# Encoder block with self-attention, gated mixing, cross-attention and mixture of experts

A Trainium2 kernel in Tile, and a series of changes to it. Each change is traced through the code, then its result is given.

Most float32 operands are split into a high and a low float32r part, and `mm3` forms a product of two such operands on TensorE from three matmuls into a PSUM bank. The class `Weights`, with its instance `W`, streams weights in order: a DMA fills a raw tile, `pump` converts one half at a time with ScalarE plus VectorE or GpSimd, and `done` returns a half's slot and pumps again. The attention loop over `sl` pipelines scores, normalisation, transposes and the value product, while `run_fill` interleaves projection units from the generator `fill`. Each unit is followed by one `tick`, which emits the delayed steps queued by `later`. PSUM tags `F`, `T`, `S` and `O` have two banks each, and Tile orders accesses and slot reuse from the order of the code.

## The inputs

The reference program's inputs, by name, type and shape:

~~~text
x: float32 [1, 512, 1024]
mem: float32 [1, 256, 1024]
g_mix: float32 [1, 1024]
w_in: float32 [1, 1024, 3840]
g_q: float32 [1, 64]
g_k: float32 [1, 64]
w_att_out: float32 [1, 512, 1024]
sgu_ln_g: float32 [1, 512]
sgu_ln_b: float32 [1, 512]
w_s: float32 [1, 4, 128, 128]
b_s: float32 [1, 4, 128]
w_sgu_out: float32 [1, 512, 1024]
w_out: float32 [1, 1024, 1024]
g_cross: float32 [1, 1024]
g_mem: float32 [1, 1024]
w_cq: float32 [1, 1024, 512]
w_ckv: float32 [1, 1024, 1024]
w_co: float32 [1, 512, 1024]
g_moe: float32 [1, 1024]
w_rg: float32 [1, 1024, 4]
b_rg: float32 [1, 4]
w_re: float32 [1, 1024, 16]
b_re: float32 [1, 16]
w_gate: float32 [1, 16, 1024, 512]
w_up: float32 [1, 16, 1024, 512]
w_down: float32 [1, 16, 512, 1024]
g_final: float32 [1024]
~~~

## The kernel

This version passes the check below. Parts that the changes do not touch are left out, as marked.

~~~python
from contextlib import ExitStack
import concourse.bass as bass
import concourse.tile as tile
from concourse import mybir
from concourse._compat import with_exitstack
from concourse.masks import make_identity
F32 = mybir.dt.float32
F32R = mybir.dt.float32r
BF16 = mybir.dt.bfloat16
I32 = mybir.dt.int32
U32 = mybir.dt.uint32
AF = mybir.ActivationFunctionType
ALU = mybir.AluOpType
AX = mybir.AxisListType
PSUM = bass.MemoryType.PSUM
DRAM = bass.MemoryType.DRAM
P = 128
D = 1024
S = 512
NT = S // P
KT = D // P
EPS = 1e-6
NE = 16
NM = 256
BIGI = 65536.0
NCH = 6
POOLJ = 3
RSQ_MAGIC = float(0x5F3759DF - 2 ** 31)
FILL_RATE = 1.4
NR3 = 6
NR4 = 3
NTH = 6
NPP = 3
@with_exitstack
def encoder(ctx, tc, x, mem, wf, we, wr, br, gv, gcol, gqk, rope, lngb, wsT, bs, out):
    nc = tc.nc
    V, A, G, T = nc.vector, nc.scalar, nc.gpsimd, nc.tensor
    L, R = "left", "right"
    def pool(name, bufs=1, **kw):
        return tc.tile_pool(name=name, bufs=bufs, **kw)
    const = ctx.enter_context(pool("const", side=L))
    sm = ctx.enter_context(pool("small", bufs=3, side=L))
    wpool = ctx.enter_context(pool("w", side=L))
    ps_ = ctx.enter_context(pool("ps", bufs=2, space=PSUM))
# ... lines 45 to 47 left out
    def bank(tag, name, shape=(P, 512), dt=F32):
        return ps_.tile(list(shape), dt, tag=tag, name=name)
    def bcast(dst, src, n, off=0):
        G.dma_start(dst, bass.AP(tensor=src.tensor, offset=src.offset + off, ap=[[0, P], [1, n]]))
    def halves(src, k):
        v = src.rearrange("p (k c) -> p k c", k=k // 2)
        return [v[:, i] for i in range(k // 2)]
    class Weights:
        def __init__(self):
            self.order, self.raw_free, self.hl_free = [], [], []
            self.raw, self.ready, self.slots = {}, {}, {}
            self.nd = self.ncv = 0
        def add_raw(self, pl, n, tag):
            self.raw_free += [(pl, f"{tag}{i}") for i in range(n)]
        def add_hl(self, pl, n, tag):
            self.hl_free += [(pl, f"{tag}{i}") for i in range(n)]
        def issue(self, n=99):
            while self.nd < len(self.order) and self.raw_free and n > 0:
                n -= 1
                pl, tag = self.raw_free.pop(0)
                src, name, k, onpool = self.order[self.nd]
                r = pl.tile([P, 2048], F32, tag=tag, name=f"r_{name}")
                nc.sync.dma_start(r, src)
                self.raw[self.nd] = (r, (pl, tag))
                self.nd += 1
        def pump(self, n=1):
            for _ in range(n):
# ... lines 75 to 79 left out
                r, slot = self.raw[c]
                pl, tag = self.hl_free.pop(0)
                h = pl.tile([P, 1024], F32R, tag="h" + tag, name=f"h{i}_{name}")
                l = pl.tile([P, 1024], F32R, tag="l" + tag, name=f"l{i}_{name}")
                rr = r[:, i * 1024:(i + 1) * 1024]
                A.activation(h, rr, AF.Copy)
                (G if onpool else V).tensor_tensor(l, rr, h, op=ALU.subtract)
                self.ready[c, i] = list(zip(halves(h, k), halves(l, k)))
                self.slots[c, i] = (pl, tag)
# ... lines 89 to 93 left out
        def half(self, c, i):
            while (c, i) not in self.ready:
                n0 = self.ncv
                self.pump()
                assert self.ncv > n0, (c, i, self.order[c][1])
            return self.ready[c, i]
        def chunk(self, c):
            return self.half(c, 0) + self.half(c, 1)
        def done(self, c, i, n=1):
            self.hl_free.append(self.slots.pop((c, i)))
            del self.ready[c, i]
            self.pump(n)
        def done2(self, c, n=1):
            self.done(c, 0, n)
            self.done(c, 1, n)
    W = Weights()
    cid = {}
# ... lines 111 to 119 left out
    def add_e(e, js):
        for j in js:
            cid[e, j] = len(W.order)
            W.order.append((we[e, j], f"e{e}_{j}", 4, j == POOLJ))
# ... lines 124 to 133 left out
    hTH = hpool.tile([P, KT, S], F32R, name="hTH")
    hTL = hpool.tile([P, KT, S], F32R, name="hTL")
    mg_s = ExitStack()
    mg = mg_s.enter_context(pool("mg", side=L))
    at_s = ExitStack()
    at = at_s.enter_context(pool("att", side=R))
    def ct(tag, shape, name, dt=F32):
        return at.tile(shape, dt, tag=tag, bufs={"c": 4, "d": 4, "pr": 3}[tag], name=name)
    xts = [ct("d", [P, D], f"xt{t}") for t in range(NT)]
    nc.sync.dma_start(xts[0], xv[:, 0, :])
    gmix = at.tile([P, D], F32, tag="uT", name="gmix")
# ... lines 145 to 150 left out
    identf = const.tile([P, P], F32, name="identf")
    make_identity(nc, identf)
    identr = const.tile([P, P], F32R, name="identr")
    V.tensor_copy(identr, identf)
    def split(dst_h, dst_l, src):
        A.activation(dst_h, src, AF.Copy)
        V.tensor_tensor(dst_l, src, dst_h, op=ALU.subtract)
    def mm3(ps, terms, first=True, last=True):
        n = len(terms)
        for i, ((ah, al), (bh, bl)) in enumerate(terms):
            T.matmul(ps, ah, bh, start=first and i == 0, stop=False)
            T.matmul(ps, ah, bl, start=False, stop=False)
            T.matmul(ps, al, bh, start=False, stop=last and i == n - 1)
    def rsqrt_core(v0, n, name):
        v1 = sm.tile([P, n], F32, tag=f"rsv{n}", name=f"v1_{name}")
        y = sm.tile([P, n], F32, tag=f"rsy{n}", name=f"y_{name}")
        t = sm.tile([P, n], F32, tag=f"rst{n}", name=f"t_{name}")
        p = sm.tile([P, n], F32, tag=f"rsp{n}", name=f"p_{name}")
        def sq(v):
            if n == 1:
                V.tensor_scalar(t, y, y, v, op0=ALU.mult, op1=ALU.mult)
            else:
                V.tensor_tensor(t, y, y, op=ALU.mult)
                V.tensor_tensor(t, t, v, op=ALU.mult)
        V.tensor_scalar(y.bitcast(I32), v0.bitcast(I32), -0.5, RSQ_MAGIC, op0=ALU.mult, op1=ALU.add)
        V.tensor_scalar(v1, v0, 9.0 / 64.0, None, op0=ALU.mult)
        sq(v0)
        V.scalar_tensor_tensor(p, t, -10.0 / 3.0, t, op0=ALU.add, op1=ALU.mult)
# ... lines 179 to 183 left out
    def rsqrt(src, mul, add, n, name):
        v0 = sm.tile([P, n], F32, tag=f"rsu{n}", name=f"v0_{name}")
        V.tensor_scalar(v0, src, mul * RS0, add * RS0, op0=ALU.mult, op1=ALU.add)
        return rsqrt_core(v0, n, name)
    def rms_scale(src, junk, name):
        ss = sm.tile([P, 1], F32, tag="ss", name=f"ss_{name}")
        A.activation(junk, src, AF.Square, accum_out=ss)
        return rsqrt(ss, 1.0 / D, EPS, 1, name)
    def tr4(src, g, name):
        pt = bank("T", f"pt{g}_{name}", (P, 4, P))
        for k in range(4):
            T.transpose(pt[:, k, :], src[:, (g + k) * P:(g + k + 1) * P], identf)
        return pt
    def transposed(src, dh, dl, t, name):
        for g in range(0, KT, 4):
            pt = tr4(src, g, name)
            split(dh[:, g:g + 4, t * P:(t + 1) * P], dl[:, g:g + 4, t * P:(t + 1) * P], pt)
    tabs = at.tile([P, 2, NT, 64], F32, tag="th", bufs=NTH, name="tabs")
    G.dma_start(tabs, rope)
    gqks = at.tile([P, 4, 64], F32, tag="th", bufs=NTH, name="gqks")
    bcast(gqks.rearrange("p a c -> p (a c)"), gqk, 256)
    rtab = [at.tile([P, 2, NT, 64], F32, tag="th", bufs=NTH, name=f"rtab{i}") for i in range(2)]
    def rope_tables():
        for i in range(4):
            G.tensor_tensor(rtab[i // 2][:, i % 2], tabs[:, i % 2], gqks[:, i:i + 1, :].to_broadcast([P, NT, 64]), op=ALU.mult)
    qst = mg.tile([P, 8, S], F32R, tag="m1", name="qst")
    kst = mg.tile([P, 2, 3, S], F32R, tag="m2", name="kst")
    def rope_mul(src, nh, t, i0, name):
        cc, sn = rtab[i0 // 2][:, 0], rtab[i0 // 2][:, 1]
        if nh == 2:
            o, u = (at.tile([P, nh, 64], F32, tag=f"k{i}", name=f"r{i}_{name}") for i in range(2))
        else:
            o, u = ct("pr", [P, nh, 64], f"ro_{name}"), ct("pr", [P, nh, 64], f"ru_{name}")
        V.tensor_tensor(o, src, cc[:, t:t + 1, :].to_broadcast([P, nh, 64]), op=ALU.mult)
        V.tensor_tensor(u[:, :, 0:32], src[:, :, 32:64], sn[:, t:t + 1, 0:32].to_broadcast([P, nh, 32]), op=ALU.mult)
        V.tensor_tensor(u[:, :, 32:64], src[:, :, 0:32], sn[:, t:t + 1, 32:64].to_broadcast([P, nh, 32]), op=ALU.mult)
        return o, u
    def hsl(t, k):
        return hTH[:, k, t * P:(t + 1) * P], hTL[:, k, t * P:(t + 1) * P]
    def norm(t):
        jk = ct("c", [P, D], f"jk{t}")
        rs = rms_scale(xts[t], jk, f"x{t}")
        V.scalar_tensor_tensor(jk, xts[t], rs, gmix, op0=ALU.mult, op1=ALU.mult)
        return jk
    qp, kc, khl, qhl, qsc = {}, {}, {}, {}, {}
    def kv(t):
        w = W.chunk(cid["kv"])
        ps = bank("F", f"kv{t}")
        mm3(ps[:, :256], [(hsl(t, k), w[k]) for k in range(KT)])
        kc[t] = at.tile([P, P], F32, tag="pp", bufs=NPP, name=f"kc{t}")
        A.activation(kc[t], ps[:, 0:128], AF.Copy)
        split(kst[:, :, 2, t * P:t * P + 64], kst[:, :, 2, t * P + 64:(t + 1) * P],
              ps[:, 128:256].rearrange("p (g c) -> p g c", g=2))
    def q(t):
        w = W.chunk(cid["q0"]) + W.chunk(cid["q1"])
        qp[t] = bank("OS"[t // 2], f"q{t}")
        mm3(qp[t], [(hsl(t, k), w[k]) for k in range(KT)])
    def qkchain(t):
        k3 = kc[t].rearrange("p (h c) -> p h c", c=64)
        q3 = qp[t].rearrange("p (h c) -> p h c", c=64)
        jk = at.tile([P, 2, 64], F32, tag="hjk", name=f"hjk{t}")
        A.activation(jk, k3, AF.Square)
        jq = ct("c", [P, 8, 64], f"hjq{t}")
        A.activation(jq, q3, AF.Square)
        s = sm.tile([P, 10], F32, tag="hs", name=f"hs{t}")
# ... lines 249 to 253 left out
        v0 = sm.tile([P, 10], F32, tag="rsu10", name=f"v0_h{t}")
        V.tensor_scalar(v0[:, 0:8], s[:, 0:8], RS0, 64.0 * EPS * RS0, op0=ALU.mult, op1=ALU.add)
        V.tensor_scalar(v0[:, 8:10], s[:, 8:10], RS0 / 64.0, EPS * RS0, op0=ALU.mult, op1=ALU.add)
        V.tensor_tensor(ko, ko, ku, op=ALU.add)
        r = rsqrt_core(v0, 10, f"h{t}")
        qsc[t] = const.tile([P, 8], F32, name=f"qsc{t}")
        V.tensor_copy(qsc[t], r[:, 0:8])
        V.tensor_tensor(ko, ko, r[:, 8:10, None].to_broadcast([P, 2, 64]), op=ALU.mult)
        kb = at.tile([P, 2, 2, 2, 64], F32R, tag="th", bufs=NTH, name=f"kb{t}")
        kh, kl = kb[:, 0], kb[:, 1]
        krb = ko[:, :, None, :].to_broadcast([P, 2, 2, 64])
        V.tensor_copy(kh, krb)
        V.tensor_tensor(kl, krb, kh, op=ALU.subtract)
        khl[t] = (kh, kl)
        o = ct("d", [P, 8, 2, 64], f"qhl{t}", F32R)
        split(o[:, :, 0], o[:, :, 1], qo)
        qhl[t] = o
    def ktr(t):
        pk = bank("T", f"pk{t}", (P, 4, P), F32R)
        for g in range(2):
            for a in range(2):
                T.transpose(pk[:, 2 * a + g, :], khl[t][a][:, g].rearrange("p a c -> p (a c)"), identr)
        A.activation(kst[:, :, 0:2, t * P:(t + 1) * P], pk.rearrange("p (a g) c -> p g a c", a=2), AF.Copy)
    def qtr(t):
        for g in range(0, 8, 4):
            pq = bank("T", f"pq{t}_{g}", (P, 4, P), F32R)
            for h in range(4):
                T.transpose(pq[:, h, :], qhl[t][:, g + h].rearrange("p a c -> p (a c)"), identr)
            A.activation(qst[:, g:g + 4, t * P:(t + 1) * P], pq, AF.Copy)
    jks = {0: norm(0)}
    transposed(jks[0], hTH, hTL, 0, "x0")
# ... lines 285 to 304 left out
    uT = at.tile([P, 4, S], F32, tag="uT", name="uT")
    vgs = {}
    lnt = {}
    def ln_consts():
        lnt["lg"] = ct("d", [P, 2, S], "lg")
        bcast(lnt["lg"].rearrange("p a c -> p (a c)"), lngb, 2 * S)
        lnt["bw"] = ct("d", [P, 2, 4, P], "bw")
        bcast(lnt["bw"][:, 0].rearrange("p a c -> p (a c)"), bs, 512)
        G.dma_start(lnt["bw"][:, 1], wsT)
    pend = []
    clk = [0]
    def later(n, fn):
        pend.append((clk[0] + n, fn))
    def tick(flush=False):
        clk[0] += 1
        while True:
            due = [p for p in pend if flush or p[0] <= clk[0]]
            if not due:
                return
            for p in due:
                pend.remove(p)
            for p in due:
                p[1]()
    C_G = 0.7978845608028654 * 0.044715
    def gelu2(dst, ps, name, after=None):
        w = ct("pr", [P, dst.shape[-1]], f"gl_{name}")
        def st4():
            V.scalar_tensor_tensor(dst, w, 1.0, dst, op0=ALU.add, op1=ALU.mult)
            if after:
                later(1, after)
        def st3():
            A.activation(w, w, AF.Tanh, scale=C_G)
            later(1, st4)
        def st2():
            V.scalar_tensor_tensor(w, w, 1.0 / 0.044715, dst, op0=ALU.add, op1=ALU.mult)
            later(1, st3)
        def st1():
            A.activation(dst, ps, AF.Copy)
            A.activation(w, ps, AF.Square)
            later(1, st2)
        later(1, st1)
    def su_units():
        for c in range(2):
            ch = cid[f"su{c}"]
            for cc in range(2):
                ps = bank("F", f"su{c}_{cc}")
                for i in range(4):
                    w = W.half(ch, i // 2)
                    mm3(ps, [((w[(2 * i + k) % 4][0][:, cc * P:(cc + 1) * P], w[(2 * i + k) % 4][1][:, cc * P:(cc + 1) * P]),
                              (hTH[:, 2 * i + k], hTL[:, 2 * i + k])) for k in range(2)], first=i == 0, last=i == 3)
                    if cc and i % 2:
                        W.done(ch, i // 2)
                    if i == 3:
                        gelu2(uT[:, 2 * c + cc], ps, f"u{c}{cc}")
                    yield
    def sv_units():
        ln_consts()
        for j in range(2):
            vgs[j] = ct("d", [P, 2, S], f"vg{j}")
        for c in range(2):
            ch = cid[f"sv{c}"]
            for t in range(NT):
                ps = bank("F", f"sv{c}_{t}")
                for i in range(2):
                    w = W.half(ch, i)
                    mm3(ps[:, :256], [(hsl(t, 4 * i + k), w[k]) for k in range(4)], first=i == 0, last=i == 1)
                    if t == NT - 1:
                        W.done(ch, i)
                    if i:
                        gelu2(vgs[t // 2][:, t % 2, c * 256:(c + 1) * 256], ps[:, :256], f"v{c}{t}",
                              (lambda t=t: ln(t)) if c else None)
                    yield
    mv = at.tile([P, NT, 2], F32, name="mv")
    def ln(t):
        st = sm.tile([P, 6], F32, tag="bst", name=f"bst{t}")
        V.bn_stats(st, vgs[t // 2][:, t % 2])
        V.bn_aggr(mv[:, t], st)
        if t == NT - 1:
            later(1, ln_scale)
    def ln_scale():
        rs = rsqrt(mv[:, :, 1], 1.0, 4.0 * EPS, NT, "ln")
        for t in range(NT):
            later(1 + 2 * t, lambda t=t: ln_apply(t, rs))
    def ln_apply(t, rs):
        vg = vgs[t // 2][:, t % 2]
        V.tensor_scalar(vg, vg, mv[:, t, 0:1], rs[:, t:t + 1], op0=ALU.subtract, op1=ALU.mult)
        G.tensor_tensor(vg, vg, lnt["lg"][:, 0], op=ALU.mult)
        G.tensor_tensor(vg, vg, lnt["lg"][:, 1], op=ALU.add)
        later(4, lambda: vm(t))
    def vm(t):
        vg = vgs[t // 2][:, t % 2]
        pm = bank("F", f"vm{t}")
        for g in range(4):
            T.matmul(pm[:, g * P:(g + 1) * P], vg[:, g * P:(g + 1) * P], lnt["bw"][:, 1, g], start=True, stop=True)
        def fin():
            tm = ct("pr", [P, 4, P], f"tm{t}")
            V.tensor_tensor(tm, pm.rearrange("p (g c) -> p g c", g=4), lnt["bw"][:, 0], op=ALU.add)
            us = uT[:, :, t * P:(t + 1) * P]
            V.scalar_tensor_tensor(us, tm, 0.5, us, op0=ALU.mult, op1=ALU.mult)
        later(1, fin)
    oT = at.tile([P, 4, S], F32, name="oT")
    sst, ptt = {}, {}
    def s_unit(u):
        h, t = divmod(u, NT)
        ps = bank("S", f"s{u}")
        qs = qst[:, h, t * P:(t + 1) * P]
        T.matmul(ps, qs, kst[:, h // 4, 0, :], start=True, stop=False)
        T.matmul(ps, qs, kst[:, h // 4, 1, :], start=False, stop=True)
        mx = sm.tile([P, 1], F32, tag="mx", name=f"mx{u}")
        V.tensor_reduce(mx, ps, axis=AX.X, op=ALU.max)
        nm = sm.tile([P, 1], F32, tag="nm", name=f"nm{u}")
        V.tensor_scalar(nm, mx, qsc[t][:, h:h + 1], -1.0, op0=ALU.mult, op1=ALU.mult)
        sx = sm.tile([P, 1], F32, tag="sx", name=f"sx{u}")
        pr = at.tile([P, S], F32, tag="pp", bufs=NPP, name=f"p{u}")
        A.activation(pr, ps, AF.Exp, bias=nm, scale=qsc[t][:, h:h + 1], accum_out=sx)
        sst[u] = (pr, sx)
    def n_unit(u):
        pr, sx = sst[u]
        rx = sm.tile([P, 1], F32, tag="rx", name=f"rx{u}")
        V.reciprocal(rx, sx)
        V.tensor_scalar(pr, pr, rx, None, op0=ALU.mult)
    def t_unit(u):
        j, tt = divmod(u, 2)
        if tt == 0:
            ptt[j] = (ct("c", [P, 4, 256], f"pth{j}", F32R), ct("c", [P, 4, 256], f"ptl{j}", F32R))
        pt = tr4(sst[u][0], 0, f"p{u}")
        s_ = slice(tt * P, (tt + 1) * P)
        A.activation(ptt[j][0][:, :, s_], pt, AF.Copy)
        lun[u] = (ptt[j][1][:, :, s_], pt, ptt[j][0][:, :, s_])
    lun = {}
    def l_unit(u):
        l_, pt, h_ = lun.pop(u)
        V.tensor_tensor(l_, pt, h_, op=ALU.subtract)
    def pv_unit(j):
        h, hf = divmod(j, 2)
        po = bank("O", f"po{j}")
        for kt in range(4):
            vv = kst[:, h // 4, 2, kt * P:(kt + 1) * P]
            T.matmul(po[:, :256], vv, ptt[j][0][:, kt], start=kt == 0, stop=False)
            T.matmul(po[:, :256], vv, ptt[j][1][:, kt], start=False, stop=kt == 3)
        ou = at.tile([64, 256], F32, tag="ou", bufs=1, name=f"ou{j}")
        A.activation(ou, po[64:128, :256], AF.Copy)
        r0 = (h % 2) * 64
        V.tensor_tensor(oT[r0:r0 + 64, h // 2, hf * 256:(hf + 1) * 256], po[0:64, :256], ou, op=ALU.add)
    gates = {}
    hS = [(hTH[:, k], hTL[:, k]) for k in range(KT)]
    def gate_units(cts):
        for ct_ in cts:
            ch = cid[f"{'ab'[ct_ % 2]}{ct_ // 2}"]
            for gi in range(2):
                w = W.half(ch, gi)
                ps = bank("F", f"g{gi}_{ct_}")
                for i in range(4):
                    mm3(ps, [(w[2 * i + k], hS[2 * i + k]) for k in range(2)], first=i == 0, last=i == 3)
                    if i == 3:
                        W.done(ch, gi)
                        th = at.tile([P, S], F32, tag="th", bufs=NTH, name=f"th{gi}_{ct_}")
                        gates[ct_, gi] = th
                        later(1, lambda th=th, ps=ps: A.activation(th, ps, AF.Tanh, scale=0.5))
                    yield
    def chain(*gs):
        for g in gs:
            yield from g
    NU = 8 * NT
    fill = chain(su_units(), sv_units(), gate_units(range(3)))
    nf = 0
    def run_fill(target):
        nonlocal nf
        while nf < target:
            nf += 1
            next(fill, None)
            tick()
    run_fill(1)
    ktr(2)
    qtr(2)
    qkchain(NT - 1)
    run_fill(6)
    ktr(3)
    qtr(3)
    nf0 = nf
    for sl in range(NU + 6):
        if sl < NU:
            s_unit(sl)
        if 1 <= sl <= NU:
            n_unit(sl - 1)
        if 3 <= sl < NU + 3:
            l_unit(sl - 3)
        if sl >= 5 and sl % 2 and (sl - 5) // 2 < NU // 2:
            pv_unit((sl - 5) // 2)
        run_fill(nf0 + int((sl + 1) * FILL_RATE))
        if 2 <= sl < NU + 2:
            t_unit(sl - 2)
    for _ in fill:
        tick()
    tick(True)
    def pairsplit(tag, src, i, name):
        h_ = ct(tag, [P, 2, S], f"{name}h{i}", F32R)
        l_ = ct(tag, [P, 2, S], f"{name}l{i}", F32R)
        split(h_, l_, src[:, 2 * i:2 * i + 2])
        return [(h_[:, k], l_[:, k]) for k in range(2)]
    mgH = mg.tile([P, KT, S], F32R, tag="m1", name="mgH")
    mgL = mg.tile([P, KT, S], F32R, tag="m2", name="mgL")
    hS = [(hTH[:, k], hTL[:, k]) for k in range(KT)]
    def yproj(cp, j, gi, src):
        ct_ = 2 * cp + j
        ch = cid[f"y{cp}"]
        w = W.half(ch, j)
        ps = bank("SO"[gi], f"y{gi}_{ct_}")
        mm3(ps, [(w[4 * gi + k], src[k]) for k in range(4)])
        th = gates[ct_, gi]
        V.scalar_tensor_tensor(th, th, 1.0, ps, op0=ALU.add, op1=ALU.mult)
        if gi:
            W.done(ch, j)
            a = gates[ct_, 0]
            V.tensor_tensor(a, a, th, op=ALU.add)
            A.activation(mgH[:, ct_], a, AF.Copy, scale=0.5)
            V.scalar_tensor_tensor(mgL[:, ct_], a, 0.5, mgH[:, ct_], op0=ALU.mult, op1=ALU.subtract)
    def yp(cp):
        for j in range(2):
            yproj(cp, j, 0, oS)
            yproj(cp, j, 1, sS)
    sS = pairsplit("d", uT, 0, "sS") + pairsplit("d", uT, 1, "sS")
    oS = pairsplit("c", oT, 0, "oS") + pairsplit("c", oT, 1, "oS")
    yp(0)
    for cp in range(1, 4):
        for _ in gate_units((3,) if cp == 1 else (2 * cp, 2 * cp + 1)):
            tick()
        tick(True)
# ... lines 533 to 536 left out
    xr = xp.tile([P, NT, D], F32, name="xr")
# ... lines 538 to 541 left out
    wrs = cr.tile([P, KT, P], F32, name="wrs")
    gcs = cr.tile([P, KT], F32, name="gcs")
    for t in range(NT):
        G.dma_start(xr[:, t, :], xv[:, t, :])
    gmem = cr.tile([P, D], F32, tag="gain", name="gmem")
    bcast(gmem, gv, D, 2 * D)
    mT = cr.tile([P, 2, KT, NM], F32R, tag="D", name="mT")
    mj = []
    for t in range(2):
        mt = cr.tile([P, D], F32, tag="P2", bufs=2, name=f"mt{t}")
# ... lines 552 to 554 left out
    def memnorm(t):
        if t == 0:
            mjn["t"] = cr.tile([P, 2, D], F32, tag="q2", bufs=1, name="mjn")
        jk = mjn["t"][:, t]
        rs = rms_scale(mj[t], jk, f"m{t}")
        V.scalar_tensor_tensor(jk, mj[t], rs, gmem, op0=ALU.mult, op1=ALU.mult)
        mjn[t] = jk
    h2H = cb.tile([P, KT, S], F32R, tag="E", bufs=2, name="h2H")
    h2L = cb.tile([P, KT, S], F32R, tag="E", bufs=2, name="h2L")
    mS = [[(mgH[:, k, t * P:(t + 1) * P], mgL[:, k, t * P:(t + 1) * P]) for k in range(KT)] for t in range(NT)]
    gx = {}
    for n in range(2):
        pso = [bank("SO"[t // 2], f"wo{n}_{t}") for t in range(NT)]
        for c in range(2):
            ch = cid[f"wo{n}{c}"]
            for i in range(2):
                w = W.half(ch, i)
                for t in range(NT):
                    if c == 0 or i == 0:
                        mm3(pso[t], [(mS[t][4 * c + 2 * i + k], w[k]) for k in range(2)],
                            first=c == 0 and i == 0, last=False)
                    else:
                        mm3(pso[t], [(mS[t][6 + k], w[k]) for k in range(2)], first=False)
                        xs = xr[:, t, n * 512:(n + 1) * 512]
                        V.tensor_tensor(xs, pso[t], xs, op=ALU.add)
                W.done(ch, i)
            if n == 0:
                memnorm(c)
            elif c == 0:
                for t in range(2):
                    transposed(mjn[t], mT[:, 0], mT[:, 1], t, f"m{t}")
                gx["c"] = cr.tile([P, D], F32, tag="gain", name="gcross")
                bcast(gx["c"], gv, D, D)
    def h2(t):
        jk = cr.tile([P, D], F32, tag="P2", bufs=2, name=f"xj{t}")
        rs = rms_scale(xr[:, t, :], jk, f"c{t}")
        V.scalar_tensor_tensor(jk, xr[:, t, :], rs, gx["c"], op0=ALU.mult, op1=ALU.mult)
        return jk
    mg_s.close()
# ... lines 594 to 596 left out
    k2 = kv2.tile([P, 2, 4, NM], F32R, name="k2")
    v2 = kv2.tile([P, 2, 2, S], F32R, name="v2")
    def k2u(c, cc):
        ch = cid[f"k2{c}"]
        w = W.chunk(ch)
        ps = bank("F", f"k2{c}_{cc}")
        cs = slice(cc * P, (cc + 1) * P)
        mm3(ps[:, :NM], [((w[k][0][:, cs], w[k][1][:, cs]), (mT[:, 0, k], mT[:, 1, k])) for k in range(KT)])
        if cc:
            W.done2(ch)
        split(k2[:, 0, 2 * c + cc], k2[:, 1, 2 * c + cc], ps[:, :NM])
    hj = {0: h2(0)}
    k2u(0, 0)
# ... lines 610 to 619 left out
    for c in range(2):
        for i in range(2):
            w = W.half(cid[f"v2{c}"], i)
            for t in range(2):
                mm3(pv2[t], [((mT[:, 0, 4 * c + 2 * i + k, t * P:(t + 1) * P], mT[:, 1, 4 * c + 2 * i + k, t * P:(t + 1) * P]),
                              w[k]) for k in range(2)], first=c == 0 and i == 0, last=c == 1 and i == 1)
            W.done(cid[f"v2{c}"], i)
        if c == 0:
            transposed(hj[3], h2H, h2L, 3, "c3")
    for t in range(2):
        split(v2[:, 0, t], v2[:, 1, t], pv2[t])
    q2 = cr.tile([P, 2, 4, S], F32R, tag="q2", name="q2")
    sc2 = 128.0 ** -0.5
    def q2u(c, hf):
        sl = slice(hf * 256, (hf + 1) * 256)
        w = W.chunk(cid[f"cq{c}"])
        for cc in range(2):
            ps = bank("SO"[cc], f"q2{hf}_{c}{cc}")
            cs = slice(cc * P, (cc + 1) * P)
            mm3(ps[:, :256], [((w[k][0][:, cs], w[k][1][:, cs]), (h2H[:, k, sl], h2L[:, k, sl])) for k in range(KT)])
            split(q2[:, 0, 2 * c + cc, sl], q2[:, 1, 2 * c + cc, sl], ps[:, :256])
        if hf:
            W.done2(cid[f"cq{c}"])
    s2t, pt2 = {}, {}
    def s2u(t, hp):
        nm_ = f"{t}_{hp}"
        sl = slice(t * P, (t + 1) * P)
        ps = bank("S", f"s2{nm_}", (P, 2, NM))
        for j in range(2):
            h = 2 * hp + j
            mm3(ps[:, j], [((q2[:, 0, h, sl], q2[:, 1, h, sl]), (k2[:, 0, h], k2[:, 1, h]))])
        mx = sm.tile([P, 2], F32, tag="mx2", name=f"mx2{nm_}")
        V.tensor_reduce(mx, ps, axis=AX.X, op=ALU.max)
        V.tensor_scalar(mx, mx, -sc2, None, op0=ALU.mult)
        if hp == 0:
            s2t[t] = cr.tile([P, 4, NM], F32, tag="P2", bufs=2, name=f"p2{t}")
        p2 = s2t[t][:, 2 * hp:2 * hp + 2]
        sx = sm.tile([P, 2], F32, tag="sx2", name=f"sx2{nm_}")
# ... lines 658 to 660 left out
        for j in range(2):
            V.tensor_scalar(p2[:, j], p2[:, j], sx[:, j:j + 1], None, op0=ALU.mult)
    def t2u(t, hp):
        hf, tt = divmod(t, 2)
        if tt == 0 and hp == 0:
            pt2[hf] = cb.tile([P, 2, 8, 256], F32R, tag="E", bufs=2, name=f"pt2{hf}")
        pb = bank("T", f"p2T{t}_{hp}", (P, 4, P))
        for j in range(2):
            for m in range(2):
                T.transpose(pb[:, 2 * j + m, :], s2t[t][:, 2 * hp + j, m * P:(m + 1) * P], identf)
        g4 = slice(4 * hp, 4 * hp + 4)
        s_ = slice(tt * P, (tt + 1) * P)
        split(pt2[hf][:, 0, g4, s_], pt2[hf][:, 1, g4, s_], pb)
    o2 = {}
    def pv2u(hf):
        if not o2:
            o2["t"] = cr.tile([P, 2, 4, S], F32R, tag="D", name="o2")
        sl = slice(hf * 256, (hf + 1) * 256)
        for h in range(4):
            ps = bank("O", f"o2{hf}_{h}")
            mm3(ps[:, :256], [((v2[:, 0, m, h * P:(h + 1) * P], v2[:, 1, m, h * P:(h + 1) * P]),
                               (pt2[hf][:, 0, 2 * h + m], pt2[hf][:, 1, 2 * h + m])) for m in range(2)])
            split(o2["t"][:, 0, h, sl], o2["t"][:, 1, h, sl], ps[:, :256])
    rtr = ctx.enter_context(pool("rtr", side=L))
    def rt_(shape, name, dt=F32):
        return rtr.tile(shape, dt, name=name)
# ... lines 687 to 690 left out
    gmoe = cr.tile([P, D], F32, tag="gain", name="gmoe")
# ... lines 692 to 703 left out
    vals = rt_([P, NT, NE, 4], "vals", BF16)
    G.tensor_copy(vals[:, :, :, 0], pid[:, :, None].to_broadcast([P, NT, NE]))
    for t in range(NT):
        G.memset(vals[:, t, :, 1], float(t * P))
    G.memset(vals[:, :, :, 2], 1.0)
    lgt = rt_([P, NT, 20], "lgt")
    h3d = dr.tile([S, D], F32, name="h3d")
    ybuf = dr.tile([2 * S, D], F32, name="ybuf")
# ... lines 712 to 727 left out
    pv2u(0)
    V.tensor_scalar(tri, iof, 0.0, None, op0=ALU.is_gt)
    V.tensor_tensor(wrs, wrs, gcs[:, :, None].to_broadcast([P, KT, P]), op=ALU.mult)
    h3T, h3r = {}, {}
    def wco(t):
        if t == 0:
            h3T["t"] = cr.tile([P, 2, KT, P], F32, tag="q2", name="h3T")
# ... lines 735 to 742 left out
        jk = cr.tile([P, D], F32, tag="P2", bufs=2, name=f"h3{t}")
        h3r[t] = (rms_scale(xr[:, t, :], jk, f"h3{t}"), jk)
    def rlog(t):
        rs, jk = h3r[t]
        for g in range(0, KT, 4):
            pt = tr4(xr[:, t, :], g, f"h3{t}")
            A.activation(h3T["t"][:, t % 2, g:g + 4], pt, AF.Copy)
        pl = bank("F", f"lg{t}")
        for k in range(KT):
            T.matmul(pl[:, :P], h3T["t"][:, t % 2, k], wrs[:, k], start=k == 0, stop=k == KT - 1)
        V.scalar_tensor_tensor(lgt[:, t, :], pl[:, :20], rs, brs, op0=ALU.mult, op1=ALU.add)
        V.scalar_tensor_tensor(jk, xr[:, t, :], rs, gmoe, op0=ALU.mult, op1=ALU.mult)
        G.dma_start(h3d[t * P:(t + 1) * P, :], jk)
    wco(0)
# ... lines 757 to 772 left out
    def bc16(ap):
        return ap[:, :, None].to_broadcast([P, NT, NE])
    iob = io16[:, None, :].to_broadcast([P, NT, NE])
    ig = io16[:, None, 0:4].to_broadcast([P, NT, 4])
    glog, elog = lgt[:, :, 0:4], lgt[:, :, 4:20]
# ... lines 778 to 793 left out
    def top(src, name):
        m = rt_([P, NT], f"m{name}")
        V.tensor_reduce(m, src, axis=AX.X, op=ALU.max)
        c = rt_([P, NT, NE], f"c{name}")
        V.tensor_tensor(c, src, bc16(m), op=ALU.is_ge)
        V.tensor_tensor(c, c, iob, op=ALU.mult)
        i = rt_([P, NT], f"i{name}")
        V.tensor_reduce(i, c, axis=AX.X, op=ALU.min)
        V.tensor_tensor(c, iob, bc16(i), op=ALU.is_equal)
        return m, i, c
# ... lines 804 to 806 left out
    M = rt_([P, NT, NE], "M", BF16)
# ... lines 808 to 825 left out
    xe = mo.tile([P, D], F32, bufs=1, name="xe")
# ... lines 827 to 831 left out
    def onehot(name, pos_t):
        oh = mo.tile([P, NT, P], BF16, tag="oh", name=f"oh_{name}")
        for t in range(NT):
            V.tensor_scalar(oh[:, t], io128, pos_t(t), None, op0=ALU.is_equal)
        return oh
    def ids(name, oh, val_t, xe):
# ... lines 838 to 840 left out
        c4 = sm.tile([P, 4], F32, tag="c4", name=f"c4_{name}")
        V.tensor_copy(c4, pi[:, :4])
        f = sm.tile([P, 3], F32, tag="f3", name=f"f3_{name}")
# ... lines 844 to 846 left out
        ix = sm.tile([P, 2], I32, tag="ix", bufs=5, name=f"ix_{name}")
# ... lines 848 to 852 left out
    def xtr(name, xe):
        xh = mo.tile([P, KT, P], F32R, tag="xh", bufs=1, name=f"xh_{name}")
        xl = mo.tile([P, KT, P], F32R, tag="xl", bufs=1, name=f"xl_{name}")
        transposed(xe, xh, xl, 0, f"xt_{name}")
        return xh, xl
    def htr(name, g):
        hh = mo.tile([P, 4, P], F32R, tag="hh", bufs=1, name=f"hh_{name}")
        hl = mo.tile([P, 4, P], F32R, tag="hl", bufs=1, name=f"hl_{name}")
        split(hh, hl, tr4(g, 0, f"h_{name}"))
        return hh, hl
    def proj(ps, st, k0, w, first, last):
        mm3(ps, [((st[0][:, k0 + k], st[1][:, k0 + k]), w[k]) for k in range(len(w))], first=first, last=last)
    def scatter(name, y, ix):
        return G.indirect_dma_start(out=ybuf, out_offset=bass.IndirectOffsetOnAxis(ap=ix[:, 1:2], axis=0),
                                    in_=y, in_offset=None, bounds_check=2 * S - 1, oob_is_err=False)
    ixs, xT, gs, hT = {}, {}, {}, {}
    ohs = {}
    def oh_e(e):
        ohs[e] = onehot(f"e{e}", lambda t: posm[:, t, e:e + 1])
    def ids_e(e):
        ixs[e] = ids(f"e{e}", ohs[e], lambda t: vals[:, t, e, :], xe)
# ... lines 874 to 908 left out
    posd = dr.tile([NE, P, NT], F32, name="posd")
    vald = dr.tile([NE, P, NT * 4], BF16, name="vald")
    cmax = rt_([P, 1], "cmax")
    def overflow_tables():
        V.tensor_reduce(cmax, cnt[:, :NE], axis=AX.X, op=ALU.max)
        V.tensor_copy(cmaxi, cmax)
        pse = rt_([P, NE, NT], "pse")
        G.tensor_copy(pse, posm.rearrange("p t e -> p e t"))
        vse = rt_([P, NE, NT, 4], "vse", BF16)
        G.tensor_copy(vse, vals.rearrange("p t e c -> p e t c"))
        G.dma_start(posd.rearrange("e p t -> p e t"), pse)
        G.dma_start(vald.rearrange("e p c -> p e c"), vse.rearrange("p e t c -> p e (t c)"))
    ybanks = {}
    def expert_period(e):
        if e < NE:
            gp, up = bank("S", f"g_e{e}"), bank("O", f"u_e{e}")
            for j in range(4):
                c = cid[e, j]
                for i in range(2):
# ... lines 928 to 936 left out
                    if j == 2 and i == 0:
                        g = mo.tile([P, 512], F32, tag="g", bufs=1, name=f"g_{e}")
# ... lines 939 to 945 left out
        if e:
            y = mo.tile([P, D], F32, tag="y", bufs=1, name=f"y_e{e - 1}")
# ... lines 948 to 966 left out
    for b in range(1, NT):
        with tc.If(nover > b * P):
            with tc.For_i(0, NE, 1) as ev:
                pe = sm.tile([P, NT], F32, tag="pe", name=f"pe{b}")
                nc.sync.dma_start(pe, posd[bass.ds(ev, 1)].rearrange("a p t -> (a p) t"))
                ve = sm.tile([P, NT, 4], BF16, tag="ve", name=f"ve{b}")
# ... lines 973 to 976 left out
                def oc(j):
                    r = wpool.tile([P, 2048], F32, tag=f"rw{j % 2}", name=f"r_o{b}_{j}")
                    nc.sync.dma_start(r, we[bass.ds(ev, 1), j].rearrange("a p c -> (a p) c"))
                    res = []
                    for i in range(2):
                        n_ = (2 * j + i) % 6
                        h = wpool.tile([P, 1024], F32R, tag=f"hb{n_}", name=f"h{i}_o{b}_{j}")
                        l = wpool.tile([P, 1024], F32R, tag=f"lb{n_}", name=f"l{i}_o{b}_{j}")
                        split(h, l, r[:, i * 1024:(i + 1) * 1024])
                        res += list(zip(halves(h, 4), halves(l, 4)))
                    return res
# ... lines 988 to 990 left out
                g = mo.tile([P, 512], F32, tag="g", bufs=1, name=f"g_o{b}")
# ... lines 992 to 994 left out
                y = mo.tile([P, D], F32, tag="y", bufs=1, name=f"y_o{b}")
# ... lines 996 to 1000 left out
    gfin = mo.tile([P, D], F32, tag="xe", bufs=1, name="gfin")
    bcast(gfin, gv, D, 4 * D)
    ov = out.rearrange("(t p) d -> p t d", p=P)
    for t in range(NT):
        for s_, w in ((0, wlo), (1, whi)):
            yt = mo.tile([P, D], F32, tag="xh" if s_ else "xl", bufs=1, name=f"yt{t}_{s_}")
            nc.sync.dma_start(yt, ybuf[s_ * S + t * P:s_ * S + (t + 1) * P, :])
            V.scalar_tensor_tensor(xr[:, t, :], yt, w[:, t:t + 1], xr[:, t, :], op0=ALU.mult, op1=ALU.add)
        jk = mo.tile([P, D], F32, tag="y", bufs=1, name=f"fj{t}")
# ... lines 1010 to 1012 left out
def layouts(i):
# ... lines 1014 to 1018 left out
    def cols(w):
        kt, n = w.shape[0] // P, w.shape[1]
        return w.reshape(kt, P, n).transpose(1, 0, 2)
    def flat(w):
        return cols(w).reshape(P, -1)
# ... lines 1024 to 1054 left out
    colp = np.tile(np.arange(64), S // 64).astype(np.float32)
# ... lines 1056 to 1070 left out
_INS = ["x", "mem", "wf", "we", "wr", "br", "gv", "gcol", "gqk", "rope", "lngb", "wsT", "bs"]
def kernel(**inputs):
# ... lines 1073 to 1078 left out
    for name in _INS:
        a = _np.ascontiguousarray(lay[name])
        arrays[f"in_{name}_dram"] = a
        args.append(nc.dram_tensor(f"in_{name}_dram", a.shape, mybir.dt.from_np(a.dtype), kind="ExternalInput").ap())
    args.append(nc.dram_tensor("out_0_dram", (1, S, D), F32, kind="ExternalOutput").ap()[0])
# ... lines 1084 to 1088 left out
~~~

## The check

Each version is built for the chip and then run in the instruction-level simulator with its race detector on. The run must end, and the outputs must be finite and agree with the reference within bounds. A version can fail by a data race (a PSUM bank conflict among them), a semaphore race, a deadlock, NaN or inf, wrong values, a read of memory that it has not written, or a refusal by the build. The simulator fills memory that was never written with NaN and refuses most reads of bytes that still belong to an earlier tile. Tile gives a tile its slot at its first write; tiles of one tag take their slots in the order in which the code first writes them, while other ready work may be reordered; a deadlock over slots is found when the kernel is built.

## Change 1, to the kernel above

~~~diff
--- before.py
+++ after.py
@@ -26,7 +26,7 @@
 NCH = 6
 POOLJ = 3
 RSQ_MAGIC = float(0x5F3759DF - 2 ** 31)
-FILL_RATE = 1.4
+FILL_RATE = 1.5
 NR3 = 6
 NR4 = 3
 NTH = 6
@@ -329,17 +329,16 @@
     def gelu2(dst, ps, name, after=None):
         w = ct("pr", [P, dst.shape[-1]], f"gl_{name}")
         def st4():
-            V.scalar_tensor_tensor(dst, w, 1.0, dst, op0=ALU.add, op1=ALU.mult)
+            V.scalar_tensor_tensor(dst, w, 1.0, ps, op0=ALU.add, op1=ALU.mult)
             if after:
                 later(1, after)
         def st3():
             A.activation(w, w, AF.Tanh, scale=C_G)
             later(1, st4)
         def st2():
-            V.scalar_tensor_tensor(w, w, 1.0 / 0.044715, dst, op0=ALU.add, op1=ALU.mult)
+            V.scalar_tensor_tensor(w, w, 1.0 / 0.044715, ps, op0=ALU.add, op1=ALU.mult)
             later(1, st3)
         def st1():
-            A.activation(dst, ps, AF.Copy)
             A.activation(w, ps, AF.Square)
             later(1, st2)
         later(1, st1)
@@ -353,7 +352,7 @@
                     mm3(ps, [((w[(2 * i + k) % 4][0][:, cc * P:(cc + 1) * P], w[(2 * i + k) % 4][1][:, cc * P:(cc + 1) * P]),
                               (hTH[:, 2 * i + k], hTL[:, 2 * i + k])) for k in range(2)], first=i == 0, last=i == 3)
                     if cc and i % 2:
-                        W.done(ch, i // 2)
+                        W.done(ch, i // 2, 2)
                     if i == 3:
                         gelu2(uT[:, 2 * c + cc], ps, f"u{c}{cc}")
                     yield
@@ -369,28 +368,22 @@
                     w = W.half(ch, i)
                     mm3(ps[:, :256], [(hsl(t, 4 * i + k), w[k]) for k in range(4)], first=i == 0, last=i == 1)
                     if t == NT - 1:
-                        W.done(ch, i)
+                        W.done(ch, i, 2)
                     if i:
                         gelu2(vgs[t // 2][:, t % 2, c * 256:(c + 1) * 256], ps[:, :256], f"v{c}{t}",
                               (lambda t=t: ln(t)) if c else None)
                     yield
-    mv = at.tile([P, NT, 2], F32, name="mv")
     def ln(t):
+        vg = vgs[t // 2][:, t % 2]
         st = sm.tile([P, 6], F32, tag="bst", name=f"bst{t}")
-        V.bn_stats(st, vgs[t // 2][:, t % 2])
-        V.bn_aggr(mv[:, t], st)
-        if t == NT - 1:
-            later(1, ln_scale)
-    def ln_scale():
-        rs = rsqrt(mv[:, :, 1], 1.0, 4.0 * EPS, NT, "ln")
-        for t in range(NT):
-            later(1 + 2 * t, lambda t=t: ln_apply(t, rs))
-    def ln_apply(t, rs):
-        vg = vgs[t // 2][:, t % 2]
-        V.tensor_scalar(vg, vg, mv[:, t, 0:1], rs[:, t:t + 1], op0=ALU.subtract, op1=ALU.mult)
+        V.bn_stats(st, vg)
+        mv = sm.tile([P, 2], F32, tag="bmv", name=f"bmv{t}")
+        V.bn_aggr(mv, st)
+        rs = rsqrt(mv[:, 1:2], 1.0, 4.0 * EPS, 1, f"ln{t}")
+        V.tensor_scalar(vg, vg, mv[:, 0:1], rs, op0=ALU.subtract, op1=ALU.mult)
         G.tensor_tensor(vg, vg, lnt["lg"][:, 0], op=ALU.mult)
         G.tensor_tensor(vg, vg, lnt["lg"][:, 1], op=ALU.add)
-        later(4, lambda: vm(t))
+        later(5, lambda: vm(t))
     def vm(t):
         vg = vgs[t // 2][:, t % 2]
         pm = bank("F", f"vm{t}")
@@ -429,12 +422,7 @@
             ptt[j] = (ct("c", [P, 4, 256], f"pth{j}", F32R), ct("c", [P, 4, 256], f"ptl{j}", F32R))
         pt = tr4(sst[u][0], 0, f"p{u}")
         s_ = slice(tt * P, (tt + 1) * P)
-        A.activation(ptt[j][0][:, :, s_], pt, AF.Copy)
-        lun[u] = (ptt[j][1][:, :, s_], pt, ptt[j][0][:, :, s_])
-    lun = {}
-    def l_unit(u):
-        l_, pt, h_ = lun.pop(u)
-        V.tensor_tensor(l_, pt, h_, op=ALU.subtract)
+        split(ptt[j][0][:, :, s_], ptt[j][1][:, :, s_], pt)
     def pv_unit(j):
         h, hf = divmod(j, 2)
         po = bank("O", f"po{j}")
@@ -482,18 +470,16 @@
     ktr(3)
     qtr(3)
     nf0 = nf
-    for sl in range(NU + 6):
+    for sl in range(NU + 5):
+        if 1 <= sl <= NU:
+            n_unit(sl - 1)
         if sl < NU:
             s_unit(sl)
-        if 1 <= sl <= NU:
-            n_unit(sl - 1)
-        if 3 <= sl < NU + 3:
-            l_unit(sl - 3)
-        if sl >= 5 and sl % 2 and (sl - 5) // 2 < NU // 2:
-            pv_unit((sl - 5) // 2)
         run_fill(nf0 + int((sl + 1) * FILL_RATE))
         if 2 <= sl < NU + 2:
             t_unit(sl - 2)
+        if sl >= 4 and sl % 2 == 0 and (sl - 4) // 2 < NU // 2:
+            pv_unit((sl - 4) // 2)
     for _ in fill:
         tick()
     tick(True)
~~~

The change makes `gelu2` read `ps` instead of a copy, normalises each row tile inside `ln`, pumps two halves per `W.done`, raises `FILL_RATE`, and reorders the attention loop with `l_unit` folded into `t_unit`. Two things are to be checked: whether each tag-`F` bank can be freed by `st4` without waiting on work that needs that bank, and whether `pv_unit(j)` follows every write of `ptt[j]`.

Tag `F` has two slots. Number the `sv_units` units from 0: tile sv0_t opens at unit 2t, and `gelu2`, called at unit 2t+1, puts `st1` to `st4` into the ticks of units 2t+1 to 2t+4. `st2` and `st4` now read `ps`, so sv0_1 keeps its bank until the tick of unit 6. Unit 6, before that tick, opens sv0_3 while sv0_1 and sv0_2 hold both slots.

Unit 6 also has `t == NT - 1`: `W.done(ch, i, 2)` returns the half just used, and `pump` emits `A.activation(h, rr, AF.Copy)` for its slot. The sv0_3 matmuls are the last readers of that half. The conversion's raw tile is loaded, and `pump` emits its subtraction on VectorE before `st4` of sv0_1, which comes in that unit's tick. The Trainium skill's PSUM page calls VectorE a strict FIFO, and `tc.manual_schedule()` keeps the order of the code, so `st4` stays behind that subtraction. The conversion waits for sv0_3, sv0_3 for `st4`, `st4` for the subtraction ahead of it, and the subtraction for the conversion: the circle closes.

`pv_unit(j)` is at iteration 2j+4, after `t_unit` wrote `ptt[j]` at 2j+2 and 2j+3, so that place is ordered.

Verdict: it deadlocks.

Result: the version deadlocked.

~~~text
DeadlockException: Deadlock detected!
Tile r_y0_1307 (needed by I-1308, InstDMACopy from kernel.py::70) is waiting for a slot of tag 'rw0' of pool 'w' (bufs=1); all of that tag's slots are held by r_b0_851.
Tile sv0_3_1272 (needed by I-1273, InstMatmult from kernel.py::161) is waiting for a slot of tag 'F' of pool 'ps' (bufs=2); all of that tag's slots are held by sv0_1_1124, sv0_2_1188.
Tile h0_b0_1285 (needed by I-1287, InstActivation from kernel.py::85) is waiting for a slot of tag 'hb4' of pool 'w' (bufs=1); all of that tag's slots are held by h0_sv0_673.
If the tiles on a line above must be live at the same time, raise bufs= for their tag or give some of them another tag.
  line 1070, in kernel: with tile.TileContext(nc) as tc:
~~~

## Change 2, to the kernel above

~~~diff
--- before.py
+++ after.py
@@ -374,23 +374,17 @@
                         gelu2(vgs[t // 2][:, t % 2, c * 256:(c + 1) * 256], ps[:, :256], f"v{c}{t}",
                               (lambda t=t: ln(t)) if c else None)
                     yield
-    mv = at.tile([P, NT, 2], F32, name="mv")
     def ln(t):
+        vg = vgs[t // 2][:, t % 2]
         st = sm.tile([P, 6], F32, tag="bst", name=f"bst{t}")
-        V.bn_stats(st, vgs[t // 2][:, t % 2])
-        V.bn_aggr(mv[:, t], st)
-        if t == NT - 1:
-            later(1, ln_scale)
-    def ln_scale():
-        rs = rsqrt(mv[:, :, 1], 1.0, 4.0 * EPS, NT, "ln")
-        for t in range(NT):
-            later(1 + 2 * t, lambda t=t: ln_apply(t, rs))
-    def ln_apply(t, rs):
-        vg = vgs[t // 2][:, t % 2]
-        V.tensor_scalar(vg, vg, mv[:, t, 0:1], rs[:, t:t + 1], op0=ALU.subtract, op1=ALU.mult)
+        V.bn_stats(st, vg)
+        mv = sm.tile([P, 2], F32, tag="bmv", name=f"bmv{t}")
+        V.bn_aggr(mv, st)
+        rs = rsqrt(mv[:, 1:2], 1.0, 4.0 * EPS, 1, f"ln{t}")
+        V.tensor_scalar(vg, vg, mv[:, 0:1], rs, op0=ALU.subtract, op1=ALU.mult)
         G.tensor_tensor(vg, vg, lnt["lg"][:, 0], op=ALU.mult)
         G.tensor_tensor(vg, vg, lnt["lg"][:, 1], op=ALU.add)
-        later(4, lambda: vm(t))
+        later(5, lambda: vm(t))
     def vm(t):
         vg = vgs[t // 2][:, t % 2]
         pm = bank("F", f"vm{t}")
~~~

The change replaces the batched `ln_scale` and `ln_apply` with a per-tile `ln(t)` that computes its own statistics, `rsqrt` and scaling, and schedules `vm(t)` five ticks later. Two things are to be checked: whether both column halves of `vgs[t // 2][:, t % 2]` are past `st4` when `ln(t)` is emitted, and whether `vm(t)` can take a tag-`F` bank between the `sv_units` and `gate_units` groups still using the two slots.

`gelu2` is called in the unit that ends `sv{c}_{t}`; that unit's tick runs `st1`, `st4` comes three ticks later and `after` one more. Counting `sv_units` from 0, column half 0 of tile t reaches `st4` at tick 2t+4 and half 1 at 2t+12. Only `c` = 1 passes the lambda, so `ln(t)` is emitted at 2t+13, behind both halves. Tile's dependencies on `vg` then order `V.bn_stats(st, vg)`, the in-place `V.tensor_scalar` and the two GpSimd operations.

`vm(t)` lands at ticks 18, 20, 22 and 24, and `fin`, which reads `pm`, one tick after each. The first three gate tiles open at units 16, 20 and 24, and their `Tanh` steps are emitted at ticks 19, 23 and 27. The last reads of sv1_3 are in `st1` at tick 15.

So at 18 only one gate bank is held. At 20 the first gate tile and vm0 were both read at 19. At 22 vm1 was read at 21, and at 24 vm2 and the second gate tile were read at 23. Two slots suffice, and each freeing read is emitted before the write that needs it.

Verdict: it passes the check.

Result: the version passed the check.

## Change 3, on top of change 2

~~~diff
--- before.py
+++ after.py
@@ -26,7 +26,7 @@
 NCH = 6
 POOLJ = 3
 RSQ_MAGIC = float(0x5F3759DF - 2 ** 31)
-FILL_RATE = 1.4
+FILL_RATE = 1.5
 NR3 = 6
 NR4 = 3
 NTH = 6
@@ -353,7 +353,7 @@
                     mm3(ps, [((w[(2 * i + k) % 4][0][:, cc * P:(cc + 1) * P], w[(2 * i + k) % 4][1][:, cc * P:(cc + 1) * P]),
                               (hTH[:, 2 * i + k], hTL[:, 2 * i + k])) for k in range(2)], first=i == 0, last=i == 3)
                     if cc and i % 2:
-                        W.done(ch, i // 2)
+                        W.done(ch, i // 2, 2)
                     if i == 3:
                         gelu2(uT[:, 2 * c + cc], ps, f"u{c}{cc}")
                     yield
@@ -369,7 +369,7 @@
                     w = W.half(ch, i)
                     mm3(ps[:, :256], [(hsl(t, 4 * i + k), w[k]) for k in range(4)], first=i == 0, last=i == 1)
                     if t == NT - 1:
-                        W.done(ch, i)
+                        W.done(ch, i, 2)
                     if i:
                         gelu2(vgs[t // 2][:, t % 2, c * 256:(c + 1) * 256], ps[:, :256], f"v{c}{t}",
                               (lambda t=t: ln(t)) if c else None)
@@ -423,12 +423,7 @@
             ptt[j] = (ct("c", [P, 4, 256], f"pth{j}", F32R), ct("c", [P, 4, 256], f"ptl{j}", F32R))
         pt = tr4(sst[u][0], 0, f"p{u}")
         s_ = slice(tt * P, (tt + 1) * P)
-        A.activation(ptt[j][0][:, :, s_], pt, AF.Copy)
-        lun[u] = (ptt[j][1][:, :, s_], pt, ptt[j][0][:, :, s_])
-    lun = {}
-    def l_unit(u):
-        l_, pt, h_ = lun.pop(u)
-        V.tensor_tensor(l_, pt, h_, op=ALU.subtract)
+        split(ptt[j][0][:, :, s_], ptt[j][1][:, :, s_], pt)
     def pv_unit(j):
         h, hf = divmod(j, 2)
         po = bank("O", f"po{j}")
@@ -476,18 +471,16 @@
     ktr(3)
     qtr(3)
     nf0 = nf
-    for sl in range(NU + 6):
+    for sl in range(NU + 5):
+        if 1 <= sl <= NU:
+            n_unit(sl - 1)
         if sl < NU:
             s_unit(sl)
-        if 1 <= sl <= NU:
-            n_unit(sl - 1)
-        if 3 <= sl < NU + 3:
-            l_unit(sl - 3)
-        if sl >= 5 and sl % 2 and (sl - 5) // 2 < NU // 2:
-            pv_unit((sl - 5) // 2)
         run_fill(nf0 + int((sl + 1) * FILL_RATE))
         if 2 <= sl < NU + 2:
             t_unit(sl - 2)
+        if sl >= 4 and sl % 2 == 0 and (sl - 4) // 2 < NU // 2:
+            pv_unit((sl - 4) // 2)
     for _ in fill:
         tick()
     tick(True)
~~~

The change raises `FILL_RATE`, pumps two halves per `W.done` in `su_units` and `sv_units`, folds `l_unit` into `t_unit`, and reorders the attention loop. Two things are to be checked: whether both tiles of `ptt[j]` are fully written before `pv_unit(j)` and fit the four tag-`c` slots, and whether the second `pump` takes only slots whose earlier readers have already been emitted.

`t_unit(2j)` and `t_unit(2j + 1)` run at iterations 2j+2 and 2j+3, and each `split` writes its `pth` and `ptl` slice at once. `pv_unit(j)` is emitted at 2j+4; the last, j = 15, is at 34, and `range(NU + 5)` reaches 36. Each `ptt[j]` takes two of four tag-`c` slots. `ptt[j + 2]` is first written at 2j+6, two iterations after `pv_unit(j)` read the pair, so the four slots hold two pairs.

`hl_free` is filled by `add_hl` and by `done`. In `su_units` a half is returned at `cc` = 1 with `i` odd, after its last `mm3`; in `sv_units` it is returned at `t == NT - 1`, after its last `mm3`. Any slot that a first or second `pump` pops therefore has its readers emitted already.

Those readers also get their bank. With units of `sv_units` numbered from 0, sv0_3 opens at unit 6 as the conversion begins to wait for it, and sv0_1 was last read by the `Square` of `st1` in the tick of unit 3. No read that frees this bank is emitted behind the conversion.

Verdict: it passes the check.

Result: the version passed the check.

## Change 4, on top of change 3

~~~diff
--- before.py
+++ after.py
@@ -329,7 +329,7 @@
     def gelu2(dst, ps, name, after=None):
         w = ct("pr", [P, dst.shape[-1]], f"gl_{name}")
         def st4():
-            V.scalar_tensor_tensor(dst, w, 1.0, dst, op0=ALU.add, op1=ALU.mult)
+            V.scalar_tensor_tensor(dst, w, 1.0, ps, op0=ALU.add, op1=ALU.mult)
             if after:
                 later(1, after)
         def st3():
~~~

The change makes `st4` of `gelu2` multiply by `ps` in PSUM instead of by the copy in `dst`. Two things are to be checked: whether the two tag-`F` slots can serve `su_units`, `sv_units`, `vm` and `gate_units` when each `ps` is held until `st4`, and whether `ps` still holds the value that `st1` copied into `dst` when `st4` reads it.

`st1` is emitted in the tick of the unit that closes a bank, and `st4` three ticks later. In `sv_units` a bank takes two units, so with units numbered from 0 sv0_1 closes at unit 3 and its `st4`, now a reader of `ps`, falls in the tick of unit 6. Unit 6 opens sv0_3 before that tick, while sv0_1 and sv0_2 hold both `F` slots. sv0_3 can start only after `st4` of sv0_1.

In unit 6 `t == NT - 1` also holds, so `W.done(ch, i, 2)` makes `pump` emit `A.activation(h, rr, AF.Copy)` into the slot of the half that sv0_3 reads last. With its raw tile loaded, this conversion is followed by its subtraction on VectorE, which `pump` emits before `st4` of sv0_1 in that unit's tick. VectorE's queue is strict FIFO on the Trainium skill's PSUM page, and `tc.manual_schedule()` keeps the order of the code, so `st4` stands behind that subtraction. The conversion waits for sv0_3 to read the half, sv0_3 for a bank, the bank for `st4`, `st4` for the subtraction ahead of it, and the subtraction for the conversion.

The value in `ps` is intact: only `mm3` writes it, and its group closes before `st1`. The two slots are what cannot serve this order.

Verdict: it deadlocks.

Result: the version deadlocked.

~~~text
DeadlockException: Deadlock detected!
Tile r_y0_1314 (needed by I-1315, InstDMACopy from kernel.py::70) is waiting for a slot of tag 'rw0' of pool 'w' (bufs=1); all of that tag's slots are held by r_b0_852.
Tile sv0_3_1279 (needed by I-1280, InstMatmult from kernel.py::161) is waiting for a slot of tag 'F' of pool 'ps' (bufs=2); all of that tag's slots are held by sv0_1_1129, sv0_2_1194.
Tile h0_b0_1292 (needed by I-1294, InstActivation from kernel.py::85) is waiting for a slot of tag 'hb4' of pool 'w' (bufs=1); all of that tag's slots are held by h0_sv0_673.
If the tiles on a line above must be live at the same time, raise bufs= for their tag or give some of them another tag.
  line 1071, in kernel: with tile.TileContext(nc) as tc:
~~~

## Change 5, on top of change 3

~~~diff
--- before.py
+++ after.py
@@ -374,17 +374,23 @@
                         gelu2(vgs[t // 2][:, t % 2, c * 256:(c + 1) * 256], ps[:, :256], f"v{c}{t}",
                               (lambda t=t: ln(t)) if c else None)
                     yield
+    mv = at.tile([P, NT, 2], F32, name="mv")
     def ln(t):
+        st = sm.tile([P, 6], F32, tag="bst", name=f"bst{t}")
+        V.bn_stats(st, vgs[t // 2][:, t % 2])
+        V.bn_aggr(mv[:, t], st)
+        if t == NT - 1:
+            later(1, ln_scale)
+    def ln_scale():
+        rs = rsqrt(mv[:, :, 1], 1.0, 4.0 * EPS, NT, "ln")
+        for t in range(NT):
+            later(1 + 2 * t, lambda t=t: ln_apply(t, rs))
+    def ln_apply(t, rs):
         vg = vgs[t // 2][:, t % 2]
-        st = sm.tile([P, 6], F32, tag="bst", name=f"bst{t}")
-        V.bn_stats(st, vg)
-        mv = sm.tile([P, 2], F32, tag="bmv", name=f"bmv{t}")
-        V.bn_aggr(mv, st)
-        rs = rsqrt(mv[:, 1:2], 1.0, 4.0 * EPS, 1, f"ln{t}")
-        V.tensor_scalar(vg, vg, mv[:, 0:1], rs, op0=ALU.subtract, op1=ALU.mult)
+        V.tensor_scalar(vg, vg, mv[:, t, 0:1], rs[:, t:t + 1], op0=ALU.subtract, op1=ALU.mult)
         G.tensor_tensor(vg, vg, lnt["lg"][:, 0], op=ALU.mult)
         G.tensor_tensor(vg, vg, lnt["lg"][:, 1], op=ALU.add)
-        later(5, lambda: vm(t))
+        later(4, lambda: vm(t))
     def vm(t):
         vg = vgs[t // 2][:, t % 2]
         pm = bank("F", f"vm{t}")
~~~

The change returns layer normalisation to the batched form, with `mv` holding all four tiles' statistics, one `ln_scale`, spaced `ln_apply` calls, and `vm(t)` four ticks later. Two things are to be checked: whether every `mv[:, t]` is written before `ln_scale` reads `mv`, and whether all `vm(t)` and `fin` steps, with their tag-`F` banks, are emitted before `pairsplit` reads `uT`.

Number the units of `sv_units` from 0, with gate units following from 16. `ln(t)` comes one tick after `st4` of column half 1, at ticks 13, 15, 17 and 19, and each call writes its own `mv[:, t]` through `V.bn_aggr(mv[:, t], st)`. `ln_scale` is queued only by `t == NT - 1` and runs at tick 20. All four columns are emitted before `rsqrt(mv[:, :, 1], 1.0, 4.0 * EPS, NT, "ln")`, and Tile orders that read behind the writes.

`ln_apply(t)` falls at ticks 21, 23, 25 and 27, `vm(t)` at 25, 27, 29 and 31, and `fin` at 26, 28, 30 and 32. Gate tiles open at 16, 20, 24, 28, 32 and 36, with each `Tanh` in the tick three units later.

At 25 the tile of unit 20 was read at 23, so a bank is free. At 27, 29 and 31 the previous `vm` bank was read one tick earlier. The gate tiles of 28 and 32 follow `Tanh` reads at 27 and 31. Two slots suffice. Gate units run to 39, and `tick(True)` drains `pend` before `pairsplit` reads `uT`.

Verdict: it passes the check.

Result: the version passed the check.

## Change 6, to the kernel above

~~~diff
--- before.py
+++ after.py
@@ -26,7 +26,7 @@
 NCH = 6
 POOLJ = 3
 RSQ_MAGIC = float(0x5F3759DF - 2 ** 31)
-FILL_RATE = 1.4
+FILL_RATE = 1.5
 NR3 = 6
 NR4 = 3
 NTH = 6
@@ -429,12 +429,7 @@
             ptt[j] = (ct("c", [P, 4, 256], f"pth{j}", F32R), ct("c", [P, 4, 256], f"ptl{j}", F32R))
         pt = tr4(sst[u][0], 0, f"p{u}")
         s_ = slice(tt * P, (tt + 1) * P)
-        A.activation(ptt[j][0][:, :, s_], pt, AF.Copy)
-        lun[u] = (ptt[j][1][:, :, s_], pt, ptt[j][0][:, :, s_])
-    lun = {}
-    def l_unit(u):
-        l_, pt, h_ = lun.pop(u)
-        V.tensor_tensor(l_, pt, h_, op=ALU.subtract)
+        split(ptt[j][0][:, :, s_], ptt[j][1][:, :, s_], pt)
     def pv_unit(j):
         h, hf = divmod(j, 2)
         po = bank("O", f"po{j}")
@@ -482,18 +477,16 @@
     ktr(3)
     qtr(3)
     nf0 = nf
-    for sl in range(NU + 6):
+    for sl in range(NU + 5):
+        if 1 <= sl <= NU:
+            n_unit(sl - 1)
         if sl < NU:
             s_unit(sl)
-        if 1 <= sl <= NU:
-            n_unit(sl - 1)
-        if 3 <= sl < NU + 3:
-            l_unit(sl - 3)
-        if sl >= 5 and sl % 2 and (sl - 5) // 2 < NU // 2:
-            pv_unit((sl - 5) // 2)
         run_fill(nf0 + int((sl + 1) * FILL_RATE))
         if 2 <= sl < NU + 2:
             t_unit(sl - 2)
+        if sl >= 4 and sl % 2 == 0 and (sl - 4) // 2 < NU // 2:
+            pv_unit((sl - 4) // 2)
     for _ in fill:
         tick()
     tick(True)
~~~

The change raises `FILL_RATE`, merges the subtraction of `l_unit` into `t_unit` through `split`, and reorders the attention loop so that `n_unit` precedes `s_unit` and `pv_unit` follows `t_unit`. Two things are to be checked: whether `pv_unit(j)` comes after both halves of `ptt[j]` are written for every `j`, and whether the tag-`c`, `pp` and `T` slots are freed by work that does not wait on their next tiles.

`t_unit(u)` is called at iteration u+2 and now writes both tiles of its slice through `split`. The two slices of `ptt[j]` are complete at iterations 2j+2 and 2j+3. `pv_unit(j)` is called at even `sl` = 2j+4, for j from 0 to 15, so the last is at 34 inside `range(NU + 5)`, which ends at 36. Every pair is written before its matmuls are emitted.

Tag `c` has four slots and each `ptt[j]` takes two. `ptt[j + 2]` is first written at 2j+6, after `pv_unit(j)` at 2j+4. Tag `pp` has `NPP` = 3 slots: `pr` of u is written by `s_unit(u)`, scaled by `n_unit(u)` at u+1, and read for the last time by `t_unit(u)` at u+2, one iteration before `s_unit(u + 3)` wants the slot.

Tag `T` has two banks, and both reads of a bank, the ScalarE copy and the VectorE subtraction, are emitted in the same `t_unit` that fills it. The readers that free a slot thus all precede its next tile in the code. `FILL_RATE` changes only how densely units are interleaved; 56 units are reached within the target of 61.

Verdict: it passes the check.

Result: the version passed the check.

## Change 7, to the kernel above

~~~diff
--- before.py
+++ after.py
@@ -369,7 +369,7 @@
                     w = W.half(ch, i)
                     mm3(ps[:, :256], [(hsl(t, 4 * i + k), w[k]) for k in range(4)], first=i == 0, last=i == 1)
                     if t == NT - 1:
-                        W.done(ch, i)
+                        W.done(ch, i, 2)
                     if i:
                         gelu2(vgs[t // 2][:, t % 2, c * 256:(c + 1) * 256], ps[:, :256], f"v{c}{t}",
                               (lambda t=t: ln(t)) if c else None)
~~~

The change makes `W.done` in `sv_units` pump two weight halves instead of one when the last row tile has used a half. Two things are to be checked: whether the second `pump` finds a loaded raw tile and a free slot whose matmul readers were all emitted earlier, and whether the halves converted earlier leave `gate_units` the weights and slots in the order that `W.half` expects.

`W.done(ch, i, 2)` stands under `t == NT - 1`, after the `mm3` that reads the half for the last row tile. `done` appends that slot to `hl_free`, and `pump` pops from its front. In the printed lines the list is filled by `add_hl` and `done` alone, so a slot taken by the first or second pass belongs to no half with a matmul still to be emitted. A pass that cannot convert leaves `self.ncv` unchanged, the case that the assert in `half` tests. The matmuls that free the slot get their bank: sv0_1 is last read by `st1`, in the tick that ends its second unit, and the two units of sv0_2 lie between that tick and the opening of sv0_3.

`gate_units` calls `w = W.half(ch, gi)`, uses the half in four `mm3` steps, and calls `W.done(ch, gi)` before asking for the next. `self.ready` is keyed by chunk and half, so earlier conversion cannot exchange two halves.

`self.ncv` still walks `W.order` in sequence, so an early half is the next unconverted one in that order. When `gate_units` finds a half missing, every half before it has been returned, and free slots remain for the loop in `half`.

Verdict: it passes the check.

Result: the version passed the check.
